# A change to a kernel

A Trainium2 kernel in Tile. Each change is traced through the code before it is run; then its result is given, and at the end why.

## The inputs

From the reference program:

~~~python
D_MODEL = 1024
BATCH = 1
SEQ = 1024
DEPTH = 1
D_MIX = D_MODEL
CONV_CH = D_MIX // 2
CONV_GROUPS = 8
CONV_K = 3
N_HEADS = 8
N_KV_HEADS = 2
HEAD_DIM = 64
ATTN_WIDTH = N_HEADS * HEAD_DIM
KV_WIDTH = N_KV_HEADS * HEAD_DIM
IN_WIDTH = 3 * CONV_CH + ATTN_WIDTH + 2 * KV_WIDTH
WINDOW = 128
BLOCK = 128
N_BUCKETS = 32
MAX_DISTANCE = 128
PEER_HEADS = 8
PEER_NKEYS = 128
PEER_EXPERTS = PEER_NKEYS * PEER_NKEYS
PEER_DK = 128
PEER_TOPK = 16
PEER_CHUNK = 128
EPS = 1e-6
kernel_name = 'hymba_conv_swa_peer_adaln_block'
_drawn_inputs = setup_inputs
def setup_inputs(seed: int = 0) -> dict:
    key = jax.random.key(seed)
    ks = jax.random.split(key, 20)
    f32 = jnp.float32
    nrm = lambda k, shp, sc: jax.random.normal(k, shp, f32) * sc
    return {
        'x': nrm(ks[0], (BATCH, SEQ, D_MODEL), 1.0),
        'c': nrm(ks[1], (BATCH, D_MODEL), 1.0),
        'w_ada': nrm(ks[2], (DEPTH, D_MODEL, 6 * D_MODEL), 0.5 * D_MODEL ** -0.5),
        'b_ada': nrm(ks[3], (DEPTH, 6 * D_MODEL), 0.02),
        'norm1_g': 1.0 + nrm(ks[4], (DEPTH, D_MODEL), 0.1),
        'w_in': nrm(ks[5], (DEPTH, D_MODEL, IN_WIDTH), D_MODEL ** -0.5),
        'conv_w': nrm(ks[6], (DEPTH, CONV_K, CONV_CH), CONV_K ** -0.5),
        'q_norm_g': 1.0 + nrm(ks[7], (DEPTH, HEAD_DIM), 0.1),
        'k_norm_g': 1.0 + nrm(ks[8], (DEPTH, HEAD_DIM), 0.1),
        'sinks': nrm(ks[9], (DEPTH, N_HEADS), 0.5),
        'rel_bias': nrm(ks[10], (N_BUCKETS, N_HEADS), 0.5),
        'conv_out_g': 1.0 + nrm(ks[11], (DEPTH, CONV_CH), 0.1),
        'attn_out_g': 1.0 + nrm(ks[12], (DEPTH, ATTN_WIDTH), 0.1),
        'w_out': nrm(ks[13], (DEPTH, D_MIX, D_MODEL), D_MIX ** -0.5),
        'norm2_g': 1.0 + nrm(ks[14], (DEPTH, D_MODEL), 0.1),
        'peer_wq': nrm(ks[15], (DEPTH, D_MODEL, PEER_HEADS * 2 * PEER_DK), D_MODEL ** -0.5),
        'peer_keys': nrm(ks[16], (DEPTH, 2, PEER_HEADS, PEER_NKEYS, PEER_DK), PEER_DK ** -0.5),
        'peer_u': nrm(ks[17], (DEPTH, PEER_EXPERTS, D_MODEL), D_MODEL ** -0.5),
        'peer_v': nrm(ks[18], (DEPTH, PEER_EXPERTS, D_MODEL), 0.5),
    }
def setup_inputs(seed=0):
    import zlib
    import numpy as np
    out = dict(_drawn_inputs(seed))
    spreads = {}
    factors = {'q_norm_g': 4.463, 'k_norm_g': 4.914, 'sinks': 64.0}
    for name, (base, spread) in spreads.items():
        noise = np.random.default_rng([zlib.crc32(name.encode()), seed]).standard_normal(out[name].shape)
        drawn = base * np.exp(spread * noise) if base else spread * noise
        out[name] = jnp.asarray(drawn.astype(out[name].dtype))
    for name, factor in factors.items():
        out[name] = (out[name] * factor).astype(out[name].dtype)
    return out
~~~

## The kernel

This version passes the check below. Parts that the changes do not touch are left out, as marked.

~~~python
import math
from contextlib import ExitStack
import numpy as np
import concourse.bass as bass
import concourse.tile as tile
from concourse import mybir
from concourse._compat import with_exitstack
F32 = mybir.dt.float32
F32R = mybir.dt.float32r
I32 = mybir.dt.int32
U32 = mybir.dt.uint32
AF = mybir.ActivationFunctionType
ALU = mybir.AluOpType
AX = mybir.AxisListType
PSUM = bass.MemoryType.PSUM
DRAM = bass.MemoryType.DRAM
P = 128
D = 1024
NC = D // P
S = 1024
NH = 8
PH = 8
TOPK = 16
EPS = 1e-6
NEG = -1e30
LOWEST = -3e38
COLS = {}
# ... lines 28 to 32 left out
NCOL = _n
CROWS = [(0, 16), (1, 8), (2, 8), (3, 8), (4, 4), (5, 4), (6, 4), (7, 4)] + [(a, 1) for a in range(8, 16)]
CSTART = np.concatenate([[0], np.cumsum([w for _, w in CROWS])]).tolist()
NCAND = CSTART[-1]
GROUPS = [(0, 384, False), (384, 384, True), (768, 256, True)]
DT0, DT = 384, 640
GT = 3
J = 4
TB = 32
POOL_HOT = 2
RATE = 0.47
SPREAD = 0.95
TOPK_RATE = 0.2
TM = 384
RING = 4
MANUAL = None
@with_exitstack
def hymba_peer_kernel(ctx: ExitStack, tc: tile.TileContext, a, out: bass.AP):
    nc = tc.nc
    V, A, G, PE = nc.vector, nc.scalar, nc.gpsimd, nc.tensor
    const = ctx.enter_context(tc.tile_pool(name="const", bufs=1))
    dram = ctx.enter_context(tc.tile_pool(name="dram", bufs=1, space=DRAM))
    gat = ctx.enter_context(tc.tile_pool(name="gat", bufs=1))
    cols = const.tile([P, NCOL], F32, name="cols")
    nc.sync.dma_start(cols, a["cols"])
    ident = const.tile([P, P], F32, name="ident")
    nc.sync.dma_start(ident, a["ident"])
    iota = const.tile([P, P], F32, name="iota")
    nc.sync.dma_start(iota, a["iota"])
    iota16 = iota[:, 0:16]
    identr = const.tile([P, P], F32R, name="identr")
    A.copy(identr, ident)
    onesd = const.tile([P, P], F32, name="onesd")
    V.memset(onesd, 1.0 / D)
    ones = const.tile([P, P], F32, name="ones")
    V.memset(ones, 1.0)
    epsc = const.tile([P, 1], F32, name="epsc")
    V.memset(epsc, EPS)
    negsink = const.tile([P, NH], F32, name="negsink")
    mod = const.tile([P, 48], F32, name="mod")
    gs = const.tile([P, 16], F32, name="gs")
    qg8 = const.tile([P, 1], F32, name="qg8")
    def col(name, i=0):
        return cols[:, COLS[name][0] + i:COLS[name][0] + i + 1]
    def colr(name):
        return cols[:, COLS[name][0]:COLS[name][1]]
    x2d = dram.tile([S, D], F32, name="x2d")
    h2d = dram.tile([GT * P, D], F32, name="h2d")
    g2d = dram.tile([P, D], F32, name="g2d")
    h2s = dram.tile([2, P, NC, DT], F32, name="h2s")
    gd = dram.tile([DT // TB, P, P, TB], F32, name="gd")
    biasd = dram.tile([P, NH, 384], F32, name="biasd")
    cond = const.tile([P, 8], F32, name="cond")
    A.activation(cond, colr("c"), AF.Silu)
    V.tensor_scalar(qg8, col("qg"), 0.125, None, op0=ALU.mult)
    V.tensor_scalar(negsink, colr("sink"), -1.0, None, op0=ALU.mult)
    fe = ExitStack()
    big = fe.enter_context(tc.tile_pool(name="big", bufs=8))
    wp = fe.enter_context(tc.tile_pool(name="wp", bufs=3))
    tp = fe.enter_context(tc.tile_pool(name="tp", bufs=2))
    t1 = fe.enter_context(tc.tile_pool(name="t1", bufs=1))
    hot = ExitStack()
    lv = hot.enter_context(tc.tile_pool(name="lv", bufs=1, side="right"))
    sel = hot.enter_context(tc.tile_pool(name="sel", bufs=1, side="right"))
    gp = hot.enter_context(tc.tile_pool(name="gp", bufs=2, space=PSUM, side="right"))
    pj = fe.enter_context(tc.tile_pool(name="pj", bufs=2, space=PSUM))
    pm = fe.enter_context(tc.tile_pool(name="pm", bufs=3, space=PSUM))
    kpv = t1.tile([P, P], F32, name="kpv")
    vpv = t1.tile([P, P], F32, name="vpv")
    upv = t1.tile([P, 4, 2], F32, name="upv")
    V.memset(upv, 0.0)
    stat = t1.tile([P, 5, 10], F32, name="stat")
    nc.sync.dma_start(stat, a["stat"])
    back = t1.tile([10, 5, P], F32, name="back")
    nc.sync.dma_start(back, a["back"])
    def ada(parts, ap):
        for i in parts:
            acc = ap.tile([P, D], F32, name="acc", bufs=1)
            for c in range(NC):
                wt = ap.tile([P, D], F32, name="wt", bufs=3)
                nc.sync.dma_start(wt, a["w_ada"][i, :, c, :])
                if c == 0:
                    V.tensor_scalar(acc, wt, cond[:, c:c + 1], None, op0=ALU.mult)
                else:
                    V.scalar_tensor_tensor(acc, wt, cond[:, c:c + 1], acc, op0=ALU.mult, op1=ALU.add)
                yield
            if i < 5:
                mps = pm.tile([P, 8], F32, name="pm")
                for m in range(NC):
                    PE.matmul(mps[:, m:m + 1], acc[:, P * m:P * (m + 1)], ones[:, 0:1], start=True, stop=True)
                V.tensor_add(mod[:, 8 * i:8 * i + 8], mps, cols[:, COLS["b"][0] + 8 * i:COLS["b"][0] + 8 * i + 8])
            else:
                b2 = tp.tile([P, D], F32, name="s_sb", bufs=1)
                nc.sync.dma_start(b2, a["b_g2"])
                for h in range(2):
                    ps = pm.tile([P, 512], F32, name="pm")
                    PE.matmul(ps, ones, acc[:, 512 * h:512 * h + 512], start=True, stop=True)
                    V.tensor_add(b2[:, 512 * h:512 * h + 512], ps, b2[:, 512 * h:512 * h + 512])
                nc.sync.dma_start(g2d, b2)
            if i == 1:
                V.scalar_tensor_tensor(gs[:, 0:8], mod[:, 8:16], 1.0, colr("g1"), op0=ALU.add, op1=ALU.mult)
            if i == 4:
                V.scalar_tensor_tensor(gs[:, 8:16], mod[:, 32:40], 1.0, colr("g2"), op0=ALU.add, op1=ALU.mult)
    def bias_table(ap):
        relb = ap.tile([32, NH], F32, name="relb", bufs=1)
        nc.sync.dma_start(relb, a["rel_bias"])
        bkt = ap.tile([32, 384], F32, name="bkt", bufs=1)
        nc.sync.dma_start(bkt, a["bucket"])
        bmask = ap.tile([P, 384], F32, name="bmask", bufs=1)
        nc.sync.dma_start(bmask, a["bmask"])
        rb = ap.tile([32, NH, P], F32, name="rb", bufs=1)
        V.tensor_copy(rb, relb.unsqueeze(2).to_broadcast([32, NH, P]))
        for h in range(NH):
            bp = pm.tile([P, 384], F32, name="pm")
            PE.matmul(bp, rb[:, h, :], bkt, start=True, stop=True)
            bt = ap.tile([P, 384], F32, name="bt")
            V.tensor_add(bt, bp, bmask)
            nc.sync.dma_start(biasd[:, h, :], bt)
    shifted = bass.AP(tensor=biasd.tensor, offset=biasd.offset + 127,
                      ap=[[NH * 384 - 1, P], [384, NH], [1, 2 * P]])
    tasks = []
    def bg(us):
        for t in list(tasks):
            t[2] += us * t[1]
            while t[2] >= 1.0:
                t[2] -= 1.0
                if next(t[0], 0) == 0:
                    tasks.remove(t)
                    break
    def drain(t):
        if t in tasks:
            for _ in t[0]:
                pass
            tasks.remove(t)
    def add(gen, rate):
        t = [gen, rate, 0.0]
        tasks.append(t)
        return t
    def bigt(name, dt, cnt=2):
        return [big.tile([P, 4, TM], dt, name=f"{name}{i}", tag="big") for i in range(cnt)]
    def tmp(name, w=TM, **k):
        if name == "q":
            k["bufs"] = 3
        return tp.tile([P, w], F32, name=name, **k)
    def ch(t, c):
        return t[c // 4][:, c % 4, :]
    def proj(wsrc, sH, sL, T):
        bg(24 * T / 2400 + 0.5)
        pt = pj.tile([P, TM], F32, name="pj")
        for h in range(2):
            w = wp.tile([P, 4, P], F32, name="wraw")
            nc.sync.dma_start(w, wsrc[:, 4 * h:4 * h + 4, :])
            wH = wp.tile([P, 4, P], F32R, name="wH")
            wL = wp.tile([P, 4, P], F32R, name="wL")
            A.copy(wH, w)
            G.tensor_tensor(wL, w, wH.bitcast(F32), op=ALU.subtract)
            for c in range(4):
                for k, (wl, sr) in enumerate(((wH, sH), (wH, sL), (wL, sH))):
                    PE.matmul(pt[:, 0:T], wl[:, c, :], sr[h][:, c, 0:T],
                              start=(h == 0 and c == 0 and k == 0), stop=(h == 1 and c == 3 and k == 2))
        return pt[:, 0:T]
    def norm_mod(chunk, gsc, shc, H, L, T):
        pt = pj.tile([P, TM], F32, name="pj")
        for c in range(NC):
            sq = tmp("sq")
            A.activation(sq[:, 0:T], chunk(c), AF.Square)
            PE.matmul(pt[:, 0:T], onesd, sq[:, 0:T], start=(c == 0), stop=(c == NC - 1))
        r = tmp("rstd", bufs=1)
        A.activation(r[:, 0:T], pt[:, 0:T], AF.Sqrt, bias=epsc)
        V.reciprocal(r[:, 0:T], r[:, 0:T])
        for c in range(NC):
            t = tmp("t")[:, 0:T]
            V.scalar_tensor_tensor(t, chunk(c), gsc(c), r[:, 0:T], op0=ALU.mult, op1=ALU.mult)
            h = ch(H, c)[:, 0:T]
            A.activation(h, t, AF.Identity, bias=shc(c))
            V.scalar_tensor_tensor(ch(L, c)[:, 0:T], t, shc(c), h.bitcast(F32), op0=ALU.add, op1=ALU.subtract)
    def xchunk(c, t0, T):
        x = tmp("x")[:, 0:T]
        nc.sync.dma_start(x, a["xT"][:, c, t0:t0 + T])
        return x
    def norm1(t0, T):
        h = bigt("hH", F32R), bigt("hL", F32R)
        norm_mod(lambda c: xchunk(c, t0, T), lambda c: gs[:, c:c + 1], lambda c: mod[:, c:c + 1], *h, T)
        return h
    def group_stats(chunks, T):
        pt = pj.tile([P, TM], F32, name="pj")
        for i, src in enumerate(chunks):
            sq = tmp("sq")[:, 0:T]
            A.activation(sq, src, AF.Square)
            PE.matmul(pt[0:10, 0:T], stat[:, i, :], sq, start=(i == 0), stop=(i == len(chunks) - 1))
        r = tp.tile([P, TM + 2], F32, name="grs", tag="u", bufs=1)[0:10]
        A.activation(r[:, 0:T], pt[0:10, 0:T], AF.Sqrt, bias=epsc[0:10])
        V.reciprocal(r[:, 0:T], r[:, 0:T])
        def bcast(i):
            bp = pj.tile([P, TM], F32, name="pj")
            PE.matmul(bp[:, 0:T], back[:, i, :], r[:, 0:T], start=True, stop=True)
            return bp[:, 0:T]
        return bcast
    def front(t0, T, hs, dense, nxt):
        nb = T // P
        hH, hL = hs
        bias = t1.tile([P, NH, 2 * P], F32, name="bias", tag="bk")
        nc.sync.dma_start(bias, shifted)
        kT = t1.tile([P, P + TM], F32, name="kT")
# ... lines 237 to 240 left out
        qT = t1.tile([P, 4, TM], F32, name="qT")
# ... lines 242 to 250 left out
        vv = t1.tile([P, TM // P + 1, P], F32, name="vv")
        if t0:
            V.tensor_copy(vv[:, 0, :], vpv)
        for b in range(nb):
            tpp = pm.tile([P, P], F32, name="pm")
# ... lines 256 to 259 left out
        def conv():
            ys = []
            for cc in range(4):
# ... lines 263 to 265 left out
                u = tp.tile([P, TM + 2], F32, name="u", bufs=1)
# ... lines 267 to 282 left out
        def attention():
            for b in range(nb):
# ... lines 285 to 287 left out
                po = pm.tile([P, NH, 64], F32, name="po", bufs=1)
                den = tmp("den", NH)
                for kv in range(2):
                    pr = slice(64 * kv, 64 * kv + 64)
                    s_sb = tp.tile([P, 4, 2 * P], F32, name="s_sb", bufs=1)
                    mx = tmp("mx", 4)
                    hs = slice(4 * kv, 4 * kv + 4)
                    for c0 in (0, 2):
                        sp = pm.tile([P, 2, 2 * P], F32, name="pm")
# ... lines 297 to 312 left out
                    for c0 in (0, 2):
                        tpp = pm.tile([P, 2, 2, P], F32, name="pm")
                        pT = tp.tile([P, 2, 2, P], F32, name="pT")
# ... lines 316 to 335 left out
                tpp = pm.tile([P, 4, P], F32, name="pm")
# ... lines 337 to 346 left out
        for i, _ in enumerate(conv()):
            if i >= 1:
                due += per
                while due >= 1.0:
                    due -= 1.0
                    next(att, None)
        for _ in att:
            pass
        mH, mL = (mc[0], ma[0]), (mc[1], ma[1])
        x2T = bigt("x2T", F32)
        for c in range(NC):
            pt = proj(a["w_out"][c], mH, mL, T)
            V.scalar_tensor_tensor(ch(x2T, c)[:, 0:T], pt, mod[:, 16 + c:17 + c], xchunk(c, t0, T),
                                   op0=ALU.mult, op1=ALU.add)
        h2 = bigt("h2H", F32R), bigt("h2L", F32R)
        h2H, h2L = h2
        norm_mod(lambda c: ch(x2T, c)[:, 0:T], lambda c: gs[:, 8 + c:9 + c], lambda c: mod[:, 24 + c:25 + c],
                 h2H, h2L, T)
        def to_rows(dst, b, srcs, idn):
            for h in range(2):
                tpp = pm.tile([P, 4, P], F32, name="pm")
                for c in range(4):
                    for k, src in enumerate(srcs):
                        PE.matmul(tpp[:, c, :], src[h][:, c, P * b:P * b + P], idn,
                                  start=(k == 0), stop=(k == len(srcs) - 1))
                xt = tmp("o", 512)
                A.copy(xt, tpp.rearrange("p c q -> p (c q)"))
                nc.sync.dma_start(dst[t0 + P * b:t0 + P * b + P, 512 * h:512 * h + 512], xt)
# ... lines 375 to 384 left out
        keysT = t1.tile([P, 2 * PH, P], F32, name="keysT", tag="bk")
        nc.sync.dma_start(keysT, a["keysT"])
        va = [lv.tile([P, 2 * PH, 16], F32, name="va", bufs=5) for b in range(nb)]
        iu = [lv.tile([P, 2 * PH, 16], U32, name="iu", bufs=5) for b in range(nb)]
        for mm in range(0, 16, 2):
# ... lines 390 to 396 left out
            for b in range(nb):
                tpp = pm.tile([P, 2, P], F32, name="pm")
                for i, m in enumerate(ms):
                    PE.matmul(tpp[:, i, :], qs[i][:, P * b:P * b + P], keysT[:, m, :], start=True, stop=True)
                s = lv.tile([P, 2, P], F32, name="sc", bufs=4)
# ... lines 402 to 406 left out
        def finish_topk():
            for b in range(nb):
                r = yield from select(va[b], iu[b])
                if dense:
                    yield from spread(t0 // P + b, *r)
                else:
                    place(t0 // P + b, *r)
        return hn, finish_topk()
    def top16(chains):
        for s, v, u in chains:
            V.max(v[:, 0:8], s)
        for s, v, u in chains:
            V.max_index(u[:, 0:8], v[:, 0:8], s)
        for s, v, u in chains:
            V.match_replace(s, v[:, 0:8], s, LOWEST)
        for s, v, u in chains:
            V.max(v[:, 8:16], s)
        for s, v, u in chains:
            V.max_index(u[:, 8:16], v[:, 8:16], s)
    def select(va, iu):
        idf = sel.tile([P, 2 * PH, 16], F32, name="idf")
        A.copy(idf, iu)
        va4 = va.rearrange("p (h s) k -> p h s k", s=2)
        id4 = idf.rearrange("p (h s) k -> p h s k", s=2)
        cand = sel.tile([P, PH, NCAND], F32, name="cand")
        def pairs(a0, na, nbb, st):
            o4 = cand[:, :, st:st + na * nbb].rearrange("p h (x y) -> p h x y", y=nbb)
            V.tensor_tensor(o4, va4[:, :, 0, a0:a0 + na].unsqueeze(3).to_broadcast([P, PH, na, nbb]),
                            va4[:, :, 1, 0:nbb].unsqueeze(2).to_broadcast([P, PH, na, nbb]), op=ALU.add)
# ... lines 436 to 439 left out
        top = sel.tile([P, PH, 16], F32, name="top")
        pu = sel.tile([P, PH, 16], U32, name="pu")
# ... lines 442 to 445 left out
        g = sel.tile([P, PH, 16], F32, name="g")
        V.tensor_tensor(g, top, top[:, :, 0:1].to_broadcast([P, PH, 16]), op=ALU.subtract)
        A.activation(g, g, AF.Exp)
        gsum = sel.tile([P, PH], F32, name="gsum")
        V.tensor_reduce(out=gsum, in_=g, op=ALU.add, axis=AX.X)
        V.reciprocal(gsum, gsum)
        V.tensor_tensor(g, g, gsum.unsqueeze(2).to_broadcast([P, PH, 16]), op=ALU.mult)
        n = PH * 16
        pi = pu.rearrange("p h k -> p (h k)")
        def ft(name, **k):
            return sel.tile([P, n], F32, name=name, **k)
        def bits(op, imm, name):
            u = sel.tile([P, n], U32, name="bits", bufs=2)
            V.tensor_scalar(u, pi, imm, None, op0=op)
            f = ft(name)
            A.copy(f, u)
            return f
        yield
        aa = bits(ALU.logical_shift_right, 3, "aa")
        a3 = bits(ALU.logical_shift_right, 2, "a3")
        st = bits(ALU.bitwise_and, 56, "st")
        st3 = bits(ALU.bitwise_and, 60, "st3")
        pf = ft("pf")
        A.copy(pf, pi)
        V.tensor_scalar(aa, aa, -1.0, 3.0, op0=ALU.add, op1=ALU.min)
        V.tensor_scalar(a3, a3, -6.0, 7.0, op0=ALU.add, op1=ALU.min)
        V.scalar_tensor_tensor(aa, aa, 0.0, a3, op0=ALU.max, op1=ALU.max)
        V.scalar_tensor_tensor(aa, pf, -48.0, aa, op0=ALU.add, op1=ALU.max)
        V.scalar_tensor_tensor(st, pf, 16.0, st, op0=ALU.is_ge, op1=ALU.mult)
        V.scalar_tensor_tensor(st3, pf, 40.0, st3, op0=ALU.is_ge, op1=ALU.mult)
        V.tensor_tensor(st, st, st3, op=ALU.max)
        V.scalar_tensor_tensor(st3, pf, 56.0, pf, op0=ALU.is_ge, op1=ALU.mult)
        V.tensor_tensor(st, st, st3, op=ALU.max)
        V.tensor_tensor(st, pf, st, op=ALU.subtract)
        yield
        res = []
        for s, src in ((0, aa), (1, st)):
            r = ft(f"pick{s}", tag=("a3", "st3")[s])
            r3 = r.rearrange("p (h k) -> p h k", h=PH)
            s3 = src.rearrange("p (h k) -> p h k", h=PH)
            sh = [P, 4, 16, 16]
            for h0 in (0, 4):
                eq = sel.tile(sh, F32, name="eq")
                V.tensor_tensor(eq, s3[:, h0:h0 + 4].unsqueeze(3).to_broadcast(sh),
                                iota16.unsqueeze(1).unsqueeze(1).to_broadcast(sh), op=ALU.is_equal)
                V.tensor_tensor(eq, eq, id4[:, h0:h0 + 4, s, :].unsqueeze(2).to_broadcast(sh), op=ALU.mult)
                V.tensor_reduce(out=r3[:, h0:h0 + 4], in_=eq, op=ALU.add, axis=AX.X)
                yield
            res.append(r)
        return res[0], res[1], g.rearrange("p h k -> p (h k)")
    eidx = const.tile([P, GT, P], I32, name="eidx")
    gate = const.tile([P, GT, P], F32, name="gate")
    env = {}
    def place(ti, ia, ib, g):
        V.scalar_tensor_tensor(ia, ia, 128.0, ib, op0=ALU.mult, op1=ALU.add)
        V.tensor_copy(eidx[:, ti, :], ia)
        V.tensor_copy(gate[:, ti, :], g)
    def spread(ti, ia, ib, g):
        gb = env["gb"]
        tps = gp.tile([P, 3, P], F32, name="gps")
        for k, src in enumerate((ia, ib, g)):
            PE.transpose(tps[:, k, :], src, ident)
        tr = gb.tile([P, 3, P], F32, name="tr", bufs=2)
        A.copy(tr, tps)
        ng = gb.tile([P, 3, P], F32, name="ng", bufs=2)
        A.activation(ng, tps, AF.Copy, scale=-1.0)
        for q in range(P // TB):
            stage = gb.tile([P, P, TB], F32, name="stage", bufs=env.get("stages", 1))
            for t4 in range(0, TB, 4):
                ps = gp.tile([P, 4, P], F32, name="gps")
                ois, ojs = [], []
                for x in range(4):
                    t = q * TB + t4 + x
                    oi = gb.tile([P, P], F32, name="oi", bufs=6)
                    if x == 0:
                        A.activation(oi, iota, AF.Abs, bias=ng[:, 0, t:t + 1])
                        A.activation(oi, oi, AF.Relu, scale=-1.0, bias=ones[:, 0:1])
                    else:
                        (G if x < 1 + POOL_HOT else V).tensor_scalar(oi, iota, tr[:, 0, t:t + 1], None,
                                                                     op0=ALU.is_equal)
                    ois.append(oi)
                for x in range(4):
                    t = q * TB + t4 + x
                    oj = gb.tile([P, P], F32, name="oj", bufs=3)
                    V.tensor_scalar(oj, iota, tr[:, 1, t:t + 1], tr[:, 2, t:t + 1], op0=ALU.is_equal, op1=ALU.mult)
                    PE.matmul(ps[:, x, :], ois[x], oj, start=True, stop=True)
                A.copy(stage[:, :, t4:t4 + 4], ps.rearrange("p t j -> p j t"))
                yield
            nc.sync.dma_start(gd[(ti * P - DT0) // TB + q], stage)
    def gather():
        state = {}
        def fetch(u):
            ti, n = divmod(u, 2 * P + 2)
            r = gat.tile([P, D], F32, name="rows", bufs=RING)
            if n == 2 * P:
                nc.sync.dma_start(r, g2d)
            elif n > 2 * P:
                nc.sync.dma_start(r, x2d[P * ti:P * ti + P, :])
            else:
                if n == 0:
                    state["h2"] = gat.tile([P, D], F32, name="h2", bufs=1)
                    nc.sync.dma_start(state["h2"], h2d[P * ti:P * ti + P, :])
                    state["aw"] = gat.tile([P, P], F32, name="aw", bufs=2)
                table, k = (a["u"], n) if n < P else (a["v"], n - P)
                G.indirect_dma_start(out=r, out_offset=None, in_=table,
                                     in_offset=bass.IndirectOffsetOnAxis(ap=eidx[:, ti, k:k + 1], axis=0))
            return r
        total = GT * (2 * P + 2)
        ring = [fetch(u) for u in range(RING - 1)]
        for u in range(total):
            ti, n = divmod(u, 2 * P + 2)
            if n == 0:
                aw, h2 = state["aw"], state["h2"]
            r = ring.pop(0)
            k = n % P
            if n < P:
                V.tensor_tensor_reduce(out=r, in0=r, in1=h2, op0=ALU.mult, op1=ALU.add, scale=1.0,
                                       scalar=0.0, accum_out=aw[:, k:k + 1])
            elif n == P:
                acc = gat.tile([P, D], F32, name="acc", bufs=1)
                A.activation(aw, aw, AF.Gelu_apprx_tanh)
                V.tensor_tensor(aw, aw, gate[:, ti, :], op=ALU.mult)
                V.tensor_scalar(acc, r, aw[:, k:k + 1], None, op0=ALU.mult)
            elif n < 2 * P:
                V.scalar_tensor_tensor(acc, r, aw[:, k:k + 1], acc, op0=ALU.mult, op1=ALU.add)
            elif n == 2 * P:
                V.tensor_tensor(acc, acc, r, op=ALU.mult)
            else:
                V.tensor_tensor(acc, acc, r, op=ALU.add)
                nc.sync.dma_start(out[P * ti:P * ti + P, :], acc)
            if u + RING - 1 < total:
                ring.append(fetch(u + RING - 1))
            yield
    def finish(ti, acc):
        g2 = gat.tile([P, D], F32, name="rows", bufs=RING)
        nc.sync.dma_start(g2, g2d)
        x2 = gat.tile([P, D], F32, name="rows", bufs=RING)
        nc.sync.dma_start(x2, x2d[P * ti:P * ti + P, :])
        V.tensor_tensor(acc, acc, g2, op=ALU.mult)
        V.tensor_tensor(acc, acc, x2, op=ALU.add)
        nc.sync.dma_start(out[P * ti:P * ti + P, :], acc)
    def dense(tail):
        es = ExitStack()
        da = es.enter_context(tc.tile_pool(name="da", bufs=1))
        pa = es.enter_context(tc.tile_pool(name="pa", bufs=2, space=PSUM))
        n = DT // 2
        nt = DT // P
        h2 = [da.tile([P, NC, DT], F32R, name=f"h2{k}") for k in range(2)]
        for k in range(2):
            G.dma_start(h2[k], h2s[k])
        W, GG, AT, GW = {}, {}, {}, {}
        U = {}
        def usplit(j, mid=None, post=None):
            if j < P:
                U[j] = []
            for h in range(2):
                if j < P:
                    raw = da.tile([P, 4, P], F32, name="uraw", bufs=2)
                    nc.sync.dma_start(raw, a["uT"][j, :, 4 * h:4 * h + 4, :])
                    uH = da.tile([P, 4, P], F32R, name="uH", bufs=4)
                    uL = da.tile([P, 4, P], F32R, name="uL", bufs=4)
                    A.copy(uH, raw)
                    G.tensor_tensor(uL, raw, uH.bitcast(F32), op=ALU.subtract)
                    U[j].append((uH, uL))
                bg(3.2)
                if (mid, post)[h]:
                    (mid, post)[h]()
        def up(j):
            pt = pa.tile([P, 2, 512], F32, name="pa")
            for h, (uH, uL) in enumerate(U.pop(j)):
                for c in range(4):
                    for k, (l, r) in enumerate(((uH, 0), (uH, 1), (uL, 0))):
                        for s in range(2):
                            PE.matmul(pt[:, s, 0:n], l[:, c, :], h2[r][:, 4 * h + c, s * n:s * n + n],
                                      start=(h == 0 and c == 0 and k == 0), stop=(h == 1 and c == 3 and k == 2))
            AT[j] = pt
        def gload(g):
            if g < P // J:
                gt = dp.tile([P, DT // TB, J * TB], F32, name="gt", bufs=2)
                GG[g] = gt
                step = DT // TB // 5
                for b in range(0, DT // TB, step):
                    nc.sync.dma_start(gt[:, b:b + step, :],
                                      gd[b:b + step, :, J * g:J * g + J, :].rearrange("b i j t -> i b (j t)"))
                    yield
        def gelu(j):
            pt = AT.pop(j)
            gw = da.tile([P, DT], F32, name="gw", bufs=2)
            A.activation(gw.rearrange("p (s n) -> p s n", s=2), pt[:, :, 0:n], AF.Gelu_apprx_tanh)
            GW[j] = gw
        def weigh1(j):
            if j not in GW:
                gelu(j)
            g3 = GW[j].rearrange("p (b t) -> p b t", t=TB)
            V.tensor_tensor(g3, g3, GG[j // J][:, :, (j % J) * TB:(j % J) * TB + TB], op=ALU.mult)
        def weigh2(j):
            gw = GW.pop(j)
            wH = dp.tile([P, DT], F32R, name="wdH", bufs=7)
            wL = dp.tile([P, DT], F32R, name="wdL", bufs=7)
            A.copy(wH, gw)
            V.tensor_tensor(wL, gw, wH.bitcast(F32), op=ALU.subtract)
            W[j] = (wH, wL)
        VV = {}
        def vload(g, dh, x):
            j = J * g + x
            raw = dp.tile([P, 512], F32, name="vraw", bufs=2)
            nc.sync.dma_start(raw, a["v"].rearrange("(i j) d -> j i d", j=P)[j, :, 512 * dh:512 * dh + 512])
            vH = dp.tile([P, 512], F32R, name="vdH", bufs=7)
            vL = dp.tile([P, 512], F32R, name="vdL", bufs=7)
            A.copy(vH, raw)
            V.tensor_tensor(vL, raw, vH.bitcast(F32), op=ALU.subtract)
            VV[j, dh] = (vH, vL)
        def down(g, dh, extra):
            js = range(J * g, J * g + J)
            for tt in range(nt):
                bg(2.57)
                next(extra, None)
                pt = pv.tile([P, 512], F32, name="pv")
                m = 0
                for j in js:
                    vH, vL = VV[j, dh]
                    for l, r in ((W[j][0], vH), (W[j][0], vL), (W[j][1], vH)):
                        PE.matmul(pt, l[:, P * tt:P * tt + P], r, start=(m == 0), stop=(m == 3 * J - 1))
                        m += 1
                adds.append((g, acc[:, tt, 512 * dh:512 * dh + 512], pt))
                if len(adds) > 1:
                    flush()
        adds = []
        def flush():
            g, dst, pt = adds.pop(0)
            if g == 0:
                A.copy(dst, pt)
            else:
                V.tensor_tensor(dst, dst, pt, op=ALU.add)
        def vloads(g, dh, xs):
            for x in xs:
                vload(g, dh, x)
                yield
        usplit(0)
        usplit(1)
        for n_, _ in enumerate(tail):
            bg(2.0)
            if n_ == 16:
                up(0)
            elif n_ == 48:
                up(1)
        hot.close()
        dp = es.enter_context(tc.tile_pool(name="dp", bufs=1, reuse_waits="tile"))
        pv = es.enter_context(tc.tile_pool(name="pv", bufs=4, space=PSUM))
        acc = dp.tile([P, nt, D], F32, name="dacc")
        for _ in gload(0):
            pass
        add(gather(), RATE)
        with tc.manual_schedule(engines=MANUAL):
            for j in range(1, P + 3):
                g, ph = j // J - 1, j % J
                if g >= 0:
# ... lines 703 to 705 left out
                    elif ph == 1:
                        vload(g, 0, 2)
                        vload(g, 0, 3)
                    elif ph == 2:
                        vload(g, 1, 3)
                if j <= P:
                    usplit(j + 1, lambda: weigh1(j - 1), lambda: weigh2(j - 1))
                if 1 < j < P:
                    up(j)
                ex = gload(g + 2) if ph == 2 else iter(())
                if g >= 0 and ph in (1, 2):
                    down(g, ph - 1, vloads(g, 1, range(3)) if ph == 1 else ex)
                if g >= 0 and ph == 3:
                    flush()
                for _ in ex:
                    pass
            while adds:
                flush()
            while tasks:
                bg(1.0)
            for tt in range(nt):
                finish(DT0 // P + tt, acc[:, tt, :])
        es.close()
    nxts = [g[:2] for g in GROUPS[1:]] + [None]
    with tc.tile_pool(name="ada", bufs=2, side="right") as ap:
        for _ in ada((1, 0), ap):
            pass
        hs = norm1(*GROUPS[0][:2])
        bias_table(ap)
        rest = add(ada((2, 4, 3, 5), ap), 0.35)
        hs, prev = front(*GROUPS[0][:2], hs, False, nxts[0])
        drain(rest)
    gbc = tc.tile_pool(name="gb", bufs=1, side="right")
    env["gb"] = gbc.__enter__()
    rate = TOPK_RATE
    for (t0, T, kind), nxt in zip(GROUPS[1:], nxts[1:]):
        prev = add(prev, rate)
        hs, ft = front(t0, T, hs, kind, nxt)
        drain(prev)
        prev, rate = ft, SPREAD
    fe.close()
    gbc.__exit__(None, None, None)
    env["gb"] = hot.enter_context(tc.tile_pool(name="gb2", bufs=1, side="right"))
    env["stages"] = 3
    dense(prev)
def _bucket(dist):
    d = np.maximum(dist, 1).astype(np.float32)
    large = 16 + (np.log(d / np.float32(16)) / np.float32(math.log(8)) * np.float32(16)).astype(np.int32)
    return np.where(dist < 16, dist, np.minimum(large, 31))
def _layout(i):
    f = np.ascontiguousarray
# ... lines 757 to 764 left out
    def cut(w):
        return f(w.reshape(NC, P, -1, P).transpose(2, 1, 0, 3))
    def colm(v):
        return v.reshape(-1, P).T
    cols = np.concatenate([
        colm(i["c"][0]), colm(i["norm1_g"][0]), colm(i["norm2_g"][0]), colm(i["b_ada"][0]),
        i["conv_w"][0].reshape(12, P).T, colm(i["conv_out_g"][0]), colm(i["attn_out_g"][0]),
        np.tile(i["q_norm_g"][0], 2)[:, None], np.tile(i["k_norm_g"][0], 2)[:, None],
        np.tile(i["sinks"][0], (P, 1))], axis=1)
# ... lines 774 to 800 left out
def kernel(**inputs):
    import concourse.bacc as bacc
    from concourse.bass_utils import run_bass_kernel_spmd
    arrays = _layout({k: np.asarray(v) for k, v in inputs.items()})
    nc = bacc.Bacc("TRN2", target_bir_lowering=False, num_devices=1)
    aps = {k: nc.dram_tensor(f"in_{k}", v.shape, mybir.dt.from_np(v.dtype), kind="ExternalInput").ap()
           for k, v in arrays.items()}
    out = nc.dram_tensor("out", (S, D), F32, kind="ExternalOutput").ap()
    with tile.TileContext(nc) as tc:
        hymba_peer_kernel(tc, aps, out)
    r = run_bass_kernel_spmd(nc, [{f"in_{k}": v for k, v in arrays.items()}], core_ids=[0])
    return np.asarray(r.results[0]["out"]).reshape(1, S, D)
~~~

## The check

Each version is built for the chip and then run in the instruction-level simulator with its race detector on. The run must end, and the outputs must be finite and agree with the reference within bounds. A version can fail by a data race, a semaphore race, a deadlock, NaN or inf, wrong values, a read of memory that it has not written, or a refusal by the build. The simulator fills memory that was never written with NaN and refuses most reads of bytes that still belong to an earlier tile. Tile gives a tile its slot at its first write; tiles of one tag take their slots in the order in which the code first writes them, while other ready work may be reordered; a deadlock over slots is found when the kernel is built.

## Change 1, to the kernel above

~~~diff
--- before.py
+++ after.py
@@ -7,6 +7,7 @@
 from concourse._compat import with_exitstack
 F32 = mybir.dt.float32
 F32R = mybir.dt.float32r
+BF16 = mybir.dt.bfloat16
 I32 = mybir.dt.int32
 U32 = mybir.dt.uint32
 AF = mybir.ActivationFunctionType
@@ -40,7 +41,10 @@
 J = 4
 TB = 32
 POOL_HOT = 2
-RATE = 0.47
+RATE0, RATE1 = 0.1, 0.47
+ADA_RATE = 0.25
+NRA = 12
+AHEAD0, AHEAD1 = 4, 6
 SPREAD = 0.95
 TOPK_RATE = 0.2
 TM = 384
@@ -59,9 +63,10 @@
     nc.sync.dma_start(ident, a["ident"])
     iota = const.tile([P, P], F32, name="iota")
     nc.sync.dma_start(iota, a["iota"])
-    iota16 = iota[:, 0:16]
     identr = const.tile([P, P], F32R, name="identr")
     A.copy(identr, ident)
+    rank = const.tile([P, 16, 16], BF16, name="rank")
+    A.copy(rank, iota[:, 0:16].unsqueeze(2).to_broadcast([P, 16, 16]))
     onesd = const.tile([P, P], F32, name="onesd")
     V.memset(onesd, 1.0 / D)
     ones = const.tile([P, P], F32, name="ones")
@@ -80,6 +85,7 @@
     h2d = dram.tile([GT * P, D], F32, name="h2d")
     g2d = dram.tile([P, D], F32, name="g2d")
     h2s = dram.tile([2, P, NC, DT], F32, name="h2s")
+    awd = dram.tile([NRA, P, DT], F32, name="awd")
     gd = dram.tile([DT // TB, P, P, TB], F32, name="gd")
     biasd = dram.tile([P, NH, 384], F32, name="biasd")
     cond = const.tile([P, 8], F32, name="cond")
@@ -150,7 +156,7 @@
             nc.sync.dma_start(biasd[:, h, :], bt)
     shifted = bass.AP(tensor=biasd.tensor, offset=biasd.offset + 127,
                       ap=[[NH * 384 - 1, P], [384, NH], [1, 2 * P]])
-    tasks = []
+    tasks, rest = [], []
     def bg(us):
         for t in list(tasks):
             t[2] += us * t[1]
@@ -191,7 +197,7 @@
                     PE.matmul(pt[:, 0:T], wl[:, c, :], sr[h][:, c, 0:T],
                               start=(h == 0 and c == 0 and k == 0), stop=(h == 1 and c == 3 and k == 2))
         return pt[:, 0:T]
-    def norm_mod(chunk, gsc, shc, H, L, T):
+    def norm_stats(chunk, T):
         pt = pj.tile([P, TM], F32, name="pj")
         for c in range(NC):
             sq = tmp("sq")
@@ -200,6 +206,10 @@
         r = tmp("rstd", bufs=1)
         A.activation(r[:, 0:T], pt[:, 0:T], AF.Sqrt, bias=epsc)
         V.reciprocal(r[:, 0:T], r[:, 0:T])
+        return r
+    def norm_mod(chunk, gsc, shc, H, L, T, r=None):
+        if r is None:
+            r = norm_stats(chunk, T)
         for c in range(NC):
             t = tmp("t")[:, 0:T]
             V.scalar_tensor_tensor(t, chunk(c), gsc(c), r[:, 0:T], op0=ALU.mult, op1=ALU.mult)
@@ -210,9 +220,10 @@
         x = tmp("x")[:, 0:T]
         nc.sync.dma_start(x, a["xT"][:, c, t0:t0 + T])
         return x
-    def norm1(t0, T):
+    def norm1(t0, T, chunk=None, r=None):
         h = bigt("hH", F32R), bigt("hL", F32R)
-        norm_mod(lambda c: xchunk(c, t0, T), lambda c: gs[:, c:c + 1], lambda c: mod[:, c:c + 1], *h, T)
+        norm_mod(chunk or (lambda c: xchunk(c, t0, T)), lambda c: gs[:, c:c + 1], lambda c: mod[:, c:c + 1],
+                 *h, T, r)
         return h
     def group_stats(chunks, T):
         pt = pj.tile([P, TM], F32, name="pj")
@@ -353,6 +364,7 @@
         for _ in att:
             pass
         mH, mL = (mc[0], ma[0]), (mc[1], ma[1])
+        drain(rest[0])
         x2T = bigt("x2T", F32)
         for c in range(NC):
             pt = proj(a["w_out"][c], mH, mL, T)
@@ -411,6 +423,8 @@
                     yield from spread(t0 // P + b, *r)
                 else:
                     place(t0 // P + b, *r)
+                    if b == 0:
+                        gtask.append(add(gather(), RATE0))
         return hn, finish_topk()
     def top16(chains):
         for s, v, u in chains:
@@ -424,7 +438,7 @@
         for s, v, u in chains:
             V.max_index(u[:, 8:16], v[:, 8:16], s)
     def select(va, iu):
-        idf = sel.tile([P, 2 * PH, 16], F32, name="idf")
+        idf = sel.tile([P, 2 * PH, 16], BF16, name="idf")
         A.copy(idf, iu)
         va4 = va.rearrange("p (h s) k -> p h s k", s=2)
         id4 = idf.rearrange("p (h s) k -> p h s k", s=2)
@@ -470,32 +484,35 @@
         V.tensor_scalar(aa, aa, -1.0, 3.0, op0=ALU.add, op1=ALU.min)
         V.tensor_scalar(a3, a3, -6.0, 7.0, op0=ALU.add, op1=ALU.min)
         V.scalar_tensor_tensor(aa, aa, 0.0, a3, op0=ALU.max, op1=ALU.max)
-        V.scalar_tensor_tensor(aa, pf, -48.0, aa, op0=ALU.add, op1=ALU.max)
+        aab = sel.tile([P, n], BF16, name="aab")
+        V.scalar_tensor_tensor(aab, pf, -48.0, aa, op0=ALU.add, op1=ALU.max)
         V.scalar_tensor_tensor(st, pf, 16.0, st, op0=ALU.is_ge, op1=ALU.mult)
         V.scalar_tensor_tensor(st3, pf, 40.0, st3, op0=ALU.is_ge, op1=ALU.mult)
         V.tensor_tensor(st, st, st3, op=ALU.max)
         V.scalar_tensor_tensor(st3, pf, 56.0, pf, op0=ALU.is_ge, op1=ALU.mult)
         V.tensor_tensor(st, st, st3, op=ALU.max)
-        V.tensor_tensor(st, pf, st, op=ALU.subtract)
+        stb = sel.tile([P, n], BF16, name="stb")
+        V.tensor_tensor(stb, pf, st, op=ALU.subtract)
         yield
         res = []
-        for s, src in ((0, aa), (1, st)):
+        for s, src in ((0, aab), (1, stb)):
             r = ft(f"pick{s}", tag=("a3", "st3")[s])
-            r3 = r.rearrange("p (h k) -> p h k", h=PH)
-            s3 = src.rearrange("p (h k) -> p h k", h=PH)
-            sh = [P, 4, 16, 16]
-            for h0 in (0, 4):
-                eq = sel.tile(sh, F32, name="eq")
-                V.tensor_tensor(eq, s3[:, h0:h0 + 4].unsqueeze(3).to_broadcast(sh),
-                                iota16.unsqueeze(1).unsqueeze(1).to_broadcast(sh), op=ALU.is_equal)
-                V.tensor_tensor(eq, eq, id4[:, h0:h0 + 4, s, :].unsqueeze(2).to_broadcast(sh), op=ALU.mult)
-                V.tensor_reduce(out=r3[:, h0:h0 + 4], in_=eq, op=ALU.add, axis=AX.X)
-                yield
+            hot1 = sel.tile([P, PH, 16, 16], BF16, name="hot1")
+            V.tensor_tensor(hot1, src.rearrange("p (h k) -> p h k", h=PH).unsqueeze(2).to_broadcast([P, PH, 16, 16]),
+                            rank.unsqueeze(1).to_broadcast([P, PH, 16, 16]), op=ALU.is_equal)
+            V.tensor_tensor(hot1, hot1, id4[:, :, s, :].unsqueeze(3).to_broadcast([P, PH, 16, 16]), op=ALU.mult)
+            yield
+            m = 8
+            while m > 1:
+                V.tensor_tensor(hot1[:, :, 0:m, :], hot1[:, :, 0:m, :], hot1[:, :, m:2 * m, :], op=ALU.add)
+                m //= 2
+            V.tensor_tensor(r.rearrange("p (h k) -> p h k", h=PH), hot1[:, :, 0, :], hot1[:, :, 1, :], op=ALU.add)
+            yield
             res.append(r)
         return res[0], res[1], g.rearrange("p h k -> p (h k)")
     eidx = const.tile([P, GT, P], I32, name="eidx")
     gate = const.tile([P, GT, P], F32, name="gate")
-    env = {}
+    gtask, env = [], {}
     def place(ti, ia, ib, g):
         V.scalar_tensor_tensor(ia, ia, 128.0, ib, op0=ALU.mult, op1=ALU.add)
         V.tensor_copy(eidx[:, ti, :], ia)
@@ -507,28 +524,29 @@
             PE.transpose(tps[:, k, :], src, ident)
         tr = gb.tile([P, 3, P], F32, name="tr", bufs=2)
         A.copy(tr, tps)
-        ng = gb.tile([P, 3, P], F32, name="ng", bufs=2)
-        A.activation(ng, tps, AF.Copy, scale=-1.0)
+        ng = gb.tile([P, 2, P], F32, name="ng", bufs=1)
+        A.activation(ng, tps[:, 0:3:2, :], AF.Copy, scale=-1.0)
         for q in range(P // TB):
             stage = gb.tile([P, P, TB], F32, name="stage", bufs=env.get("stages", 1))
             for t4 in range(0, TB, 4):
                 ps = gp.tile([P, 4, P], F32, name="gps")
-                ois, ojs = [], []
+                ois = []
                 for x in range(4):
                     t = q * TB + t4 + x
                     oi = gb.tile([P, P], F32, name="oi", bufs=6)
                     if x == 0:
                         A.activation(oi, iota, AF.Abs, bias=ng[:, 0, t:t + 1])
-                        A.activation(oi, oi, AF.Relu, scale=-1.0, bias=ones[:, 0:1])
+                        A.activation(oi, oi, AF.Relu, scale=ng[:, 1, t:t + 1], bias=tr[:, 2, t:t + 1])
                     else:
-                        (G if x < 1 + POOL_HOT else V).tensor_scalar(oi, iota, tr[:, 0, t:t + 1], None,
-                                                                     op0=ALU.is_equal)
+                        (G if x < 1 + POOL_HOT else V).tensor_scalar(
+                            oi, iota, tr[:, 0, t:t + 1], tr[:, 2, t:t + 1], op0=ALU.is_equal, op1=ALU.mult)
                     ois.append(oi)
+                t = q * TB + t4
+                oj = gb.tile([P, 4, P], F32, name="oj", bufs=2)
+                V.tensor_tensor(oj, iota.unsqueeze(1).to_broadcast([P, 4, P]),
+                                tr[:, 1, t:t + 4].unsqueeze(2).to_broadcast([P, 4, P]), op=ALU.is_equal)
                 for x in range(4):
-                    t = q * TB + t4 + x
-                    oj = gb.tile([P, P], F32, name="oj", bufs=3)
-                    V.tensor_scalar(oj, iota, tr[:, 1, t:t + 1], tr[:, 2, t:t + 1], op0=ALU.is_equal, op1=ALU.mult)
-                    PE.matmul(ps[:, x, :], ois[x], oj, start=True, stop=True)
+                    PE.matmul(ps[:, x, :], ois[x], oj[:, x, :], start=True, stop=True)
                 A.copy(stage[:, :, t4:t4 + 4], ps.rearrange("p t j -> p j t"))
                 yield
             nc.sync.dma_start(gd[(ti * P - DT0) // TB + q], stage)
@@ -576,14 +594,6 @@
             if u + RING - 1 < total:
                 ring.append(fetch(u + RING - 1))
             yield
-    def finish(ti, acc):
-        g2 = gat.tile([P, D], F32, name="rows", bufs=RING)
-        nc.sync.dma_start(g2, g2d)
-        x2 = gat.tile([P, D], F32, name="rows", bufs=RING)
-        nc.sync.dma_start(x2, x2d[P * ti:P * ti + P, :])
-        V.tensor_tensor(acc, acc, g2, op=ALU.mult)
-        V.tensor_tensor(acc, acc, x2, op=ALU.add)
-        nc.sync.dma_start(out[P * ti:P * ti + P, :], acc)
     def dense(tail):
         es = ExitStack()
         da = es.enter_context(tc.tile_pool(name="da", bufs=1))
@@ -595,11 +605,15 @@
             G.dma_start(h2[k], h2s[k])
         W, GG, AT, GW = {}, {}, {}, {}
         U = {}
-        def usplit(j, mid=None, post=None):
-            if j < P:
+        def usplit(j, mid=None, post=None, ahead=False):
+            fresh = ahead or NRA + 2 <= j < P
+            if fresh:
                 U[j] = []
+            elif j < NRA:
+                GW[j] = da.tile([P, DT], F32, name="gw", bufs=3)
+                nc.sync.dma_start(GW[j], awd[j])
             for h in range(2):
-                if j < P:
+                if fresh:
                     raw = da.tile([P, 4, P], F32, name="uraw", bufs=2)
                     nc.sync.dma_start(raw, a["uT"][j, :, 4 * h:4 * h + 4, :])
                     uH = da.tile([P, 4, P], F32R, name="uH", bufs=4)
@@ -607,7 +621,8 @@
                     A.copy(uH, raw)
                     G.tensor_tensor(uL, raw, uH.bitcast(F32), op=ALU.subtract)
                     U[j].append((uH, uL))
-                bg(3.2)
+                if j >= NRA + 2:
+                    bg(3.2)
                 if (mid, post)[h]:
                     (mid, post)[h]()
         def up(j):
@@ -630,7 +645,7 @@
                     yield
         def gelu(j):
             pt = AT.pop(j)
-            gw = da.tile([P, DT], F32, name="gw", bufs=2)
+            gw = da.tile([P, DT], F32, name="gw", bufs=3)
             A.activation(gw.rearrange("p (s n) -> p s n", s=2), pt[:, :, 0:n], AF.Gelu_apprx_tanh)
             GW[j] = gw
         def weigh1(j):
@@ -667,35 +682,57 @@
                     for l, r in ((W[j][0], vH), (W[j][0], vL), (W[j][1], vH)):
                         PE.matmul(pt, l[:, P * tt:P * tt + P], r, start=(m == 0), stop=(m == 3 * J - 1))
                         m += 1
-                adds.append((g, acc[:, tt, 512 * dh:512 * dh + 512], pt))
+                adds.append((g, tt, slice(512 * dh, 512 * dh + 512), pt))
                 if len(adds) > 1:
                     flush()
         adds = []
+        fin = {}
         def flush():
-            g, dst, pt = adds.pop(0)
+            g, tt, ds, pt = adds.pop(0)
+            dst = acc[:, tt, ds]
             if g == 0:
                 A.copy(dst, pt)
             else:
                 V.tensor_tensor(dst, dst, pt, op=ALU.add)
+            if g == P // J - 1:
+                r0 = DT0 + P * tt
+                V.tensor_tensor(dst, dst, fin["g2"][:, ds], op=ALU.mult)
+                V.tensor_tensor(dst, dst, fin["x2"][:, tt, ds], op=ALU.add)
+                nc.sync.dma_start(out[r0:r0 + P, ds], dst)
+        def final_rows():
+            x2 = da.tile([P, nt, D], F32, name="x2r", tag="h20")
+            g2 = da.tile([P, nt, D], F32, name="g2r", tag="h21")
+            nc.sync.dma_start(x2, x2d[DT0:DT0 + DT, :].rearrange("(t p) d -> p t d", p=P))
+            nc.sync.dma_start(g2[:, 0, :], g2d)
+            fin.update(x2=x2, g2=g2[:, 0, :])
         def vloads(g, dh, xs):
             for x in xs:
                 vload(g, dh, x)
                 yield
-        usplit(0)
-        usplit(1)
+        steps = 0
         for n_, _ in enumerate(tail):
             bg(2.0)
-            if n_ == 16:
-                up(0)
-            elif n_ == 48:
-                up(1)
+            if n_ >= AHEAD0 and (n_ - AHEAD0) % AHEAD1 == 0 and steps < NRA:
+                usplit(steps, ahead=True)
+                up(steps)
+                gelu(steps)
+                nc.sync.dma_start(awd[steps], GW.pop(steps))
+                steps += 1
+        while steps < NRA + 2:
+            usplit(steps, ahead=True)
+            up(steps)
+            if steps < NRA:
+                gelu(steps)
+                nc.sync.dma_start(awd[steps], GW.pop(steps))
+            steps += 1
         hot.close()
         dp = es.enter_context(tc.tile_pool(name="dp", bufs=1, reuse_waits="tile"))
         pv = es.enter_context(tc.tile_pool(name="pv", bufs=4, space=PSUM))
         acc = dp.tile([P, nt, D], F32, name="dacc")
         for _ in gload(0):
             pass
-        add(gather(), RATE)
+        usplit(0)
+        usplit(1)
         with tc.manual_schedule(engines=MANUAL):
             for j in range(1, P + 3):
                 g, ph = j // J - 1, j % J
@@ -710,8 +747,10 @@
                         vload(g, 1, 3)
                 if j <= P:
                     usplit(j + 1, lambda: weigh1(j - 1), lambda: weigh2(j - 1))
-                if 1 < j < P:
+                if NRA + 2 <= j < P:
                     up(j)
+                if j == P:
+                    final_rows()
                 ex = gload(g + 2) if ph == 2 else iter(())
                 if g >= 0 and ph in (1, 2):
                     down(g, ph - 1, vloads(g, 1, range(3)) if ph == 1 else ex)
@@ -723,18 +762,25 @@
                 flush()
             while tasks:
                 bg(1.0)
-            for tt in range(nt):
-                finish(DT0 // P + tt, acc[:, tt, :])
         es.close()
     nxts = [g[:2] for g in GROUPS[1:]] + [None]
     with tc.tile_pool(name="ada", bufs=2, side="right") as ap:
+        T0 = GROUPS[0][1]
+        x0 = bigt("x0", F32)
+        for h in range(2):
+            nc.sync.dma_start(x0[h][:, :, 0:T0], a["xT"][:, 4 * h:4 * h + 4, 0:T0])
+        def x0c(c):
+            return ch(x0, c)[:, 0:T0]
+        r0 = norm_stats(x0c, T0)
         for _ in ada((1, 0), ap):
             pass
-        hs = norm1(*GROUPS[0][:2])
+        hs = norm1(*GROUPS[0][:2], x0c, r0)
         bias_table(ap)
-        rest = add(ada((2, 4, 3, 5), ap), 0.35)
+        rest.append(add(ada((2, 4, 3), ap), ADA_RATE))
+        rest.append(add(ada((5,), ap), 0.1))
         hs, prev = front(*GROUPS[0][:2], hs, False, nxts[0])
-        drain(rest)
+        for t in rest:
+            drain(t)
     gbc = tc.tile_pool(name="gb", bufs=1, side="right")
     env["gb"] = gbc.__enter__()
     rate = TOPK_RATE
@@ -747,6 +793,7 @@
     gbc.__exit__(None, None, None)
     env["gb"] = hot.enter_context(tc.tile_pool(name="gb2", bufs=1, side="right"))
     env["stages"] = 3
+    gtask[0][1] = RATE1
     dense(prev)
 def _bucket(dist):
     d = np.maximum(dist, 1).astype(np.float32)
~~~

### Trace

1. The diff in order:
- Constants: `BF16`, `RATE0`, `RATE1`, `ADA_RATE = 0.25`, `NRA = 12`, `AHEAD0/1`.
- `rank` [128,16,16] BF16 in `const`, replacing `iota16`; DRAM tile `awd` [12,128,640].
- `rest` becomes a list. `norm_stats` is split from `norm_mod`; `norm1` takes a chunk and an `r`.
- `drain(rest[0])` comes before `x2T`; `gather()` is added as a task after the first `place`.
- `select` uses BF16 tiles and an add tree; `spread` puts the gate into `oi` and widens `oj` to four columns.
- `dense`: twelve `up`/`gelu` results are kept in `awd` and reloaded; `gw` has 3 slots; `finish` is folded into `flush`, with `final_rows` under tags `h20`/`h21`.
- Main: `x0` through tag `big`, early `norm_stats`, and two `ada` tasks, parts (2,4,3) at 0.25 and part (5,) at 0.1.

2. `rank` and `select`. `rank[p,r,k] = r`, written by `A.copy` from `iota` after its DMA. `hot1[h,r,k] = (src[h,k]==r)`, times `id4[h,r]`, then summed over r by halving: m = 8, 4, 2, then the last pair into `r`. Only one r is nonzero. Indices 0 to 127 are exact in BF16, and so are ranks 0 to 15. All operands are SBUF on VectorE, and each add writes in place over exactly its first input. The values close.

3. `spread`. `ng` now holds planes 0 and 2 of `tps`, negated: `-ia` and `-g`. For x = 0, `Relu(-g*|iota-ia| + g)` gives g at distance 0, and g(1-d) ≤ 0 clipped to 0 for d ≥ 1, since g is a softmax value. The other columns give `is_equal * g`. `oj` is the plain one-hot, column t4+x. The product equals the former one.

4. `norm_stats` early. `x0` takes 2 of 8 `big` slots and `norm1` takes 4, making 6. `r0` sits in `rstd`, bufs=1; does anything allocate `rstd` before `norm1` reads it? `ada((1, 0))` allocates only `acc`, `wt` and `pm`. Closed. `x0` is last read inside `norm1`, before `front` asks for more `big` slots.

5. `gather` early. Could it reach `eidx[:, 1, :]` before `place` writes it? Tile 0 takes 258 units. `finish_topk` now yields 9 times per row block (five, plus two per `pick`), 27 in all, at rate 0.2, and is drained at the end of the next `front`; gather runs at 0.1. Roughly 20 units are traced by then, well short of 258. `g2d` is read at n = 256, after part 5 was drained. `gtask[0]` exists because `drain(prev)` completes group 0. Closed.

6. `dense`. Steps 0 to 11 write `awd`; steps 12 and 13 leave `AT[12]`, `AT[13]` in the two `pa` slots. `usplit(0)`, `usplit(1)` and, at j = 1, `usplit(2)` fill the three `gw` slots; `weigh2(0)` frees one before `usplit(3)`. At j = 13, `weigh1(12)` frees a `pa` slot, before `up(14)` at j = 14. `final_rows` comes at j = 128, after `up(127)`; [8,640] and [5,1024] are both 20480 bytes per partition. `fin` is filled before the last group's flushes. Closed.

7. The two `ada` tasks. Both generators draw from the same pool with the same tags:
`acc = ap.tile([P, D], F32, name="acc", bufs=1)` and `wt = ap.tile([P, D], F32, name="wt", bufs=3)`.
Formerly a single generator went through parts 2, 4, 3, 5 one after another, so one `acc` was finished by its matmuls before the next was written. Now parts 2 and 5 are interleaved. Question: can part 5's `acc` start while part 2's is unfinished?

8. Run `bg` by hand. Each `proj` with T = 384 calls `bg(24*384/2400 + 0.5)` = `bg(4.34)`. The first task gains 1.085 per call, the second 0.434, and the first is served first.
- Calls 1, 2: part 2 traces c = 0, 1. Its `acc` (acc2) takes the only slot.
- Call 3: part 2 c = 2, then part 5 (1.302) traces c = 0: a `wt` load and `V.tensor_scalar(acc, wt, ...)`, the first write of acc5.
- Call 5: part 5 (2.17) traces c = 1.
- Call 7: part 2 is at 7 steps (c = 6); part 5 (3.038) traces c = 2.
- Call 8: part 2 (8.68) traces c = 7, with another `wt`.
- Call 9 (9.765) traces part 2's matmuls, the last readers of acc2, then its `mod` add and part 4's c = 0.

9. Slots under that order. acc5's first write needs acc2's slot, which is freed only after the matmuls of call 9. The scheduler may take the ready acc2 accumulations ahead of it, so this alone need not stop. But the three `wt` tiles of part 5 are loaded in tag order and their readers write acc5, so none can be released. They are the three `wt` slots. Part 2's c = 7 load, the next of the tag, then needs a slot. acc2 needs that load to finish; acc5 needs acc2 to finish; the `wt` slots need acc5. The cycle is closed.

10. Does a left-out `bg` call in `front` undo it? The lines of attention and conv are partly left out, and another step size might let c = 7 precede part 5's third step. Then acc5 takes the slot after about three of its eight steps, and part 4's `acc` waits for acc5. Part 4 traces about 2.5 `wt` tiles per part 5 step; these fill the three slots unread, while part 5 still needs about five more `wt` tiles behind them in the tag. The same cycle appears a little later. `drain(rest[0])` only traces more of the waiting parts before part 5 continues, so it does not help.

11. Weighing. The index arithmetic, gather order, `gw`/`pa` counts and last-group rows close. The interleaved `ada` generators sharing one `acc` slot and three `wt` slots do not close at either step granularity. The order is fixed by the code, and slots are assigned during the build, so the forecast is a slot deadlock found at build time, before any value is computed.

Verdict before the run: it deadlocks (chance of passing: 4 in 100).

### Result

The version deadlocked.

~~~text
DeadlockException: Deadlock detected!
Tile x_1710 (needed by I-1711, InstDMACopy from kernel.py::221) is waiting for a slot of tag 'x' (without tag= or offset=, a tile's tag is its name) of pool 'tp' (bufs=2); all of that tag's slots are held by x_1621, x_1661.
Tile acc_411 (needed by I-414, InstTensorScalarPtr from kernel.py::121) is waiting for a slot of tag 'acc' (without tag= or offset=, a tile's tag is its name) of pool 'ada' (bufs=1); all of that tag's slots are held by acc_324.
Tile keysT_2193 (needed by I-2194, InstDMACopy from kernel.py::398) is waiting for a slot of tag 'bk' of pool 't1' (bufs=1); all of that tag's slots are held by bias_321.
Tile wt_677 (needed by I-678, InstDMACopy from kernel.py::119) is waiting for a slot of tag 'wt' (without tag= or offset=, a tile's tag is its name) of pool 'ada' (bufs=3); all of that tag's slots are held by wt_412, wt_497, wt_634.
Tile vv_3544 (needed by I-3545, InstTensorCopy from kernel.py::264) is waiting for a slot of tag 'vv' (without tag= or offset=, a tile's tag is its name) of pool 't1' (bufs=1); all of that tag's slots are held by vv_615.
Tile kT_3191 (needed by I-3192, InstTensorCopy from kernel.py::249) is waiting for a slot of tag 'kT' (without tag= or offset=, a tile's tag is its name) of pool 't1' (bufs=1); all of that tag's slots are held by kT_323.
Tile wH_1645 (needed by I-1647, InstTensorCopy from kernel.py::193) is waiting for a slot of tag 'wH' (without tag= or offset=, a tile's tag is its name) of pool 'wp' (bufs=3); all of that tag's slots are held by wH_1587, wH_1605, wH_1627.
Tile wraw_1714 (needed by I-1715, InstDMACopy from kernel.py::190) is waiting for a slot of tag 'wraw' (without tag= or offset=, a tile's tag is its name) of pool 'wp' (bufs=3); all of that tag's slots are held by wraw_1643, wraw_1674, wraw_1692.
If the tiles on a line above must be live at the same time, raise bufs= for their tag or give some of them another tag.
  line 856, in kernel: with tile.TileContext(nc) as tc:
~~~

## Trying a fix

Step 9 found this fault. The message agrees: acc_411 waits for acc_324's slot, while wt_412, wt_497 and wt_634 block wt_677. Part 5 must start tracing only after the (2, 4, 3) generator ends; sequencing supplies that without extra slots, whereas separate tags would need more SBUF.

~~~diff
--- before.py
+++ after.py
@@ -366,4 +366,6 @@
         mH, mL = (mc[0], ma[0]), (mc[1], ma[1])
         drain(rest[0])
+        if t0 == 0:
+            tasks.append(rest[1])
         x2T = bigt("x2T", F32)
         for c in range(NC):
@@ -778,5 +780,5 @@
         bias_table(ap)
         rest.append(add(ada((2, 4, 3), ap), ADA_RATE))
-        rest.append(add(ada((5,), ap), 0.1))
+        rest.append([ada((5,), ap), 0.1, 0.0])
         hs, prev = front(*GROUPS[0][:2], hs, False, nxts[0])
         for t in rest:
~~~

The first drain traces part 3's final matmuls before part 5 writes acc, so each acc finishes before its successor and every wt reader can run. Part 5 then has its own slow task during the later projections, and the final loop drains any rest before the pool closes. Its s_sb tile follows attention. No slot or space is added. A space or ordering fault elsewhere, hidden by the deadlock, remains the main risk; a pass is likelier than not. Chance of passing: 80 in 100.

The patched version passed the check.

The pass confirms that starting part 5 after `drain(rest[0])` lets the build order every instruction; the patched version was not run on a chip. It cures the fault for the check and keeps both tasks and their rates. It gives up part 5's overlap with parts 2, 4 and 3, and with the work of the first `front` before `x2T`. The two hunks were run only together. The printed code shows no second place to mend.

## Why change 1 failed

The deciding rule is first-write order within a tag, which the stated check gives: a later `wt` cannot overtake the three before it, even when only the later one would let `acc` be released. Before the change, the single generator `ada((2, 4, 3, 5), ap)` protected these lines, since each part's `acc` was finished by its matmuls before the next part was traced.

On a chip. The build stops while the instructions are being ordered, so no program exists and nothing reaches a chip.

The trace in hindsight. The forecast was right, and steps 7 to 9 decided it: one `acc` slot and three `wt` slots under two interleaved generators. Step 9's own exit, that ready accumulations may go ahead, was correctly shut by the `wt` count.

Step 8's call numbers rest partly on left-out lines of `front`, which may call `bg` as well. Step 10 covers another granularity only as a guess; the holder and the waiter of `acc` in the message match step 9's order rather than step 10's.

Step 2's "each add writes in place over exactly its first input" does not hold for the last add, which writes `r`; nothing rests on it.

Step 5 does not support its "Roughly 20 units are traced by then": at least the `proj` calls of a 384-token `front` feed `bg(4.34)`, and its left-out calls cannot be counted, so the number is only an estimate. The patched version keeps that gather code and passes. Its pass also settles the doubts of steps 2 to 6 in the simulator.

To carry over. When one generator task is split into two that run interleaved, check every tag they share: a tile of the second that holds a slot while its reader waits for a slot held by the first can close a cycle.
